# A change to a kernel

A Trainium2 kernel in Tile. Each change is traced through the code before it is run; then its result is given, and at the end why.

## The inputs

From the reference program:

~~~python
D_MODEL = 2048
BATCH = 1
SEQ = 512
DEPTH = 2
HEAD_DIM = 128
H_FOX = 6
H_DSA = 6
H_MEM = 4
D_FOX = H_FOX * HEAD_DIM
D_DSA = H_DSA * HEAD_DIM
D_MEMG = H_MEM * HEAD_DIM
D_MIX = D_FOX + D_DSA + D_MEMG
IDX_HEADS = 16
IDX_DIM = 64
INDEX_TOPK = 256
N_MEM = 256
Q_BLOCK = 128
ROPE_THETA = 10000.0
LN_EPS = 1e-5
ALPHA = (2 * DEPTH) ** 0.25
BETA = (8 * DEPTH) ** -0.25
NEG = -1e30
SPLITS = (
    D_FOX, D_FOX, D_FOX, D_FOX, H_FOX,
    D_DSA, D_DSA, D_DSA, D_DSA,
    IDX_HEADS * IDX_DIM, IDX_DIM, IDX_HEADS,
    D_MEMG, D_MEMG,
)
N_IN = sum(SPLITS)
kernel_name = "hybrid_fox_dsa_memory_deepnorm"
_drawn_inputs = setup_inputs
def setup_inputs(seed: int = 0) -> dict:
    key = jax.random.key(seed)
    ks = jax.random.split(key, 8)
    x = jax.random.normal(ks[0], (BATCH, SEQ, D_MODEL), jnp.float32)
    mem = jax.random.normal(ks[1], (BATCH, N_MEM, D_MODEL), jnp.float32)
    w_in = jax.random.normal(ks[2], (DEPTH, D_MODEL, N_IN), jnp.float32) * D_MODEL ** -0.5
    b_forget = 3.0 + 0.5 * jax.random.normal(ks[3], (DEPTH, H_FOX), jnp.float32)
    w_mem_kv = jax.random.normal(ks[4], (DEPTH, D_MODEL, 2 * D_MEMG), jnp.float32) * D_MODEL ** -0.5
    w_out = jax.random.normal(ks[5], (DEPTH, D_MIX, D_MODEL), jnp.float32) * (D_MIX ** -0.5) * BETA
    ln_gain = 1.0 + 0.05 * jax.random.normal(ks[6], (DEPTH, D_MODEL), jnp.float32)
    ln_bias = 0.02 * jax.random.normal(ks[7], (DEPTH, D_MODEL), jnp.float32)
    return {"x": x, "mem": mem, "w_in": w_in, "b_forget": b_forget, "w_mem_kv": w_mem_kv,
            "w_out": w_out, "ln_gain": ln_gain, "ln_bias": ln_bias}
def setup_inputs(seed=0):
    import zlib
    import numpy as np
    out = dict(_drawn_inputs(seed))
    spreads = {}
    factors = {'mem': 3.724, 'b_forget': 22.944, 'w_mem_kv': 3.653}
    for name, (base, spread) in spreads.items():
        noise = np.random.default_rng([zlib.crc32(name.encode()), seed]).standard_normal(out[name].shape)
        drawn = base * np.exp(spread * noise) if base else spread * noise
        out[name] = __import__('jax').numpy.asarray(drawn.astype(out[name].dtype))
    for name, factor in factors.items():
        out[name] = (out[name] * factor).astype(out[name].dtype)
    return out
~~~

## The kernel

This version passes the check below. Parts that the changes do not touch are left out, as marked.

~~~python
import math
import sys
from contextlib import ExitStack
import numpy as np
import concourse.bass as bass
import concourse.tile as tile
from concourse import mybir
from concourse._compat import with_exitstack
# ... lines 9 to 14 stand in the diff
P = 128
DM = 2048
SEQ = 512
NMEM = 256
DEPTH = 2
KT = DM // P
HD = 128
H_FOX, H_DSA, H_MEM = 6, 6, 4
NH = H_FOX + H_DSA + H_MEM
IDX_HEADS, IDX_DIM = 16, 64
TOPK = 128
# ... lines 26 to 30 left out
SCALE = HD ** -0.5
# ... lines 32 to 35 left out
FQ, FK, FV, FG, FL = 0, 768, 1536, 2304, 3072
DQ, DK, DV, DG = 3078, 3846, 4614, 5382
IQ, IK, IW, MQ, MG = 6150, 7174, 7238, 7254, 7766
# ... lines 39 to 42 left out
HEADS = (("f", 0), ("f", 1), ("d", 0), ("f", 4), ("d", 1), ("f", 2), ("f", 5), ("d", 2), ("f", 3),
# ... lines 44 to 49 left out
COUNTED = ("ck", "bt", "pr", "qh", "ql", "vraw", "tanh", "vh", "vl", "pthl", "y", "rope", "kmem", "vmem",
           "pm", "pth", "ptl", "yh", "yl")
def head_number(key):
    return key[1] + {"f": 0, "d": H_FOX, "m": H_FOX + H_DSA}[key[0]]
HEAD_GROUPS = tuple(tuple(head_number(k) for k in HEADS[i:i + 4]) for i in (0, 4, 8))
OUT_GROUPS = (*HEAD_GROUPS[:2], (12, 13, 14, 15), HEAD_GROUPS[2])
ORDER = [n for g in OUT_GROUPS for n in g]
PRODUCTS = {
    "P1": ("a", "A11", (0, 0), ((0, 0, 1), (0, 1, -1))),
    "P7": ("a", "S3", "T3", ((1, 1, -1),)),
    "Q4": ("a", "A22", "T4", ((1, 0, 1),)),
    "P2": ("b", "A12", (1, 0), ((0, 0, 1),)),
    "Q6": ("c", "S2", "T2", ((1, 0, -1),)),
    "Q5": ("c", "S1", "T1", ((1, 1, 1),)),
    "Q3": ("c", "S4", (1, 1), ((0, 1, 1),)),
}
# ... lines 66 to 72 stand in the diff
VAL_SECOND = (("Q5", 0), ("Q5", 1), ("Q3", 0), ("Q3", 1))
VAL_CHAIN = {"P1": "d", "P7": "a", "Q6": "a", "Q4": "a", "P2": "d", "Q5": "c", "Q3": "c"}
VAL_OPENS = ("P1", "P7", "Q5")
VAL_ENDS = ("Q4", "P2", "Q3")
GROWN = {"Q6": ("P7", (0, 0)), "Q4": ("Q6", (1, 0))}
PAIRED = {"T1": ((0, 0), (0, 1)), "T3": ((0, 1), (1, 1))}
def layer_chunks(l):
    out = [("small", l, 0, None)]
    for j in range(8):
        out.append(("iq", l, j, IQ + j * P))
    out += [("val", l, j, g) for j in range(2 * PAIRS) for g in range(4)]
    start = {"fq": FQ, "fk": FK, "dq": DQ, "dk": DK}
    out += [(c, l, h, start[c] + h * HD) for c, h in HEAD_CHUNKS]
# ... lines 86 to 89 left out
def all_chunks():
    out = []
    for l in range(DEPTH):
        out += [("mv", l, 0, g) for g in range(4)]
        out += [("mk", l, j, j * HD) for j in range(H_MEM)]
        out += layer_chunks(l)
    return out
def stream():
# ... lines 98 to 100 left out
    def product(kind, l, name, pair, gs=(0, 1)):
        right = PRODUCTS[name][2]
        for g in gs:
            at = lambda step: where[kind, l, 2 * pair + step[1], 2 * step[0] + g]
            if name in GROWN and (kind == "val" or name == "Q4"):
                of, step = GROWN[name]
                src = ("grown", (of, at(step)))
            elif kind == "val" and right in PAIRED and pair >= IN_DRAM:
                src = ("pair", tuple(at(step) for step in PAIRED[right]))
            elif isinstance(right, str):
                src = ("sum", (kind, l, right, pair, g))
            else:
                src = ("wall", at(right))
            out.append(({"val": "vs"}.get(kind, kind), l, (name, pair), g, src))
    for i, c in enumerate(wall):
        kind, l, j = c[:3]
        if kind == "out":
            if c == ("out", l, 0, 0):
                for name, pair in OUT_ORDER:
                    product("out", l, name, pair)
        elif kind == "val":
            if c == ("val", l, 0, 0):
                for order in (VAL_FIRST, VAL_SECOND):
                    for pair in range(PAIRS):
                        for name, g in order:
                            product("val", l, name, pair, (g,))
        else:
# ... lines 128 to 138 stand in the diff
    c[64:96] = np.tile(np.arange(IW, IW + 16), 2)
    c[96:128] = np.resize(np.arange(FL, FL + H_FOX), 32)
    return c
class Clock:
    def __init__(self):
        self.at = {"PE": 0.0, "ACT": 0.0, "DVE": 0.0, "POOL": 0.0}
        self.floor = 0.0
    def charge(self, eng, op, args, kw):
        if eng == "PE":
            n = args[0].shape[-1]
# ... lines 149 to 152 left out
            self.at["PE"] += took
# ... lines 154 to 156 left out
        else:
            some = [a for a in (*args[:2], kw.get("out")) if hasattr(a, "shape")]
            n = max(int(np.prod(a.shape[1:])) for a in some)
            if eng == "ACT":
                took = 0.00086 * n + (0.28 if kw.get("accum_out") is not None else 0.08)
                if not isinstance(kw.get("scale", 1.0), float):
                    took += 0.1
            elif eng == "DVE" and op == "tensor_scalar":
                took = 0.0007 * n + 0.07
            elif eng == "DVE":
# ... lines 167 to 171 left out
        self.at[eng] = max(self.at[eng], self.at["PE"], self.floor) + took
class Metered:
    def __init__(self, clock, eng, name):
        self.clock, self.eng, self.name = clock, eng, name
    def __getattr__(self, op):
        f = getattr(self.eng, op)
        def call(*args, **kw):
            self.clock.charge(self.name, op, args, kw)
            return f(*args, **kw)
        return call
class Engines:
    def __init__(self, nc, clock):
        self.sync = nc.sync
        self.tensor = Metered(clock, nc.tensor, "PE")
        self.vector = Metered(clock, nc.vector, "DVE")
        self.scalar = Metered(clock, nc.scalar, "ACT")
        self.gpsimd = Metered(clock, nc.gpsimd, "POOL")
# ... lines 189 to 202 left out
):
    clock = Clock()
    nc = Engines(tc.nc, clock)
    consts = ctx.enter_context(tc.tile_pool(name="consts", bufs=1))
# ... lines 207 to 211 left out
    dram = ctx.enter_context(tc.tile_pool(name="dram", bufs=1, space=bass.MemoryType.DRAM))
# ... lines 213 to 218 left out
    def slot(name, dt=F32, w=512):
        t = slots.tile([P, w], dt, tag="s", name=uid(name))
        if name in COUNTED:
            out_now.append(t)
        return t
# ... lines 224 to 228 left out
    def bank(name):
        return psum.tile([P, 512], F32, tag="b", name=uid(name))
# ... lines 231 to 234 left out
        clock.floor = clock.at["ACT"]
        split_lo(src, hi, lo)
        clock.floor = 0.0
    def split_hi(src, hi):
        nc.scalar.activation(hi, src, AF.Copy)
    def split_lo(src, hi, lo):
        nc.vector.tensor_tensor(lo, src, hi.bitcast(F32), op=ALU.subtract)
    def product(ps, a, b, start, stop, more=False):
        (ah, al), (bh, bl) = a, b
        nc.tensor.matmul(ps, ah, bh, start=start, stop=False, skip_group_check=more)
        nc.tensor.matmul(ps, ah, bl, start=False, stop=False, skip_group_check=more)
        nc.tensor.matmul(ps, al, bh, start=False, stop=stop, skip_group_check=more)
# ... lines 247 to 251 left out
    for i, (kind, l, j, g, (how, key)) in enumerate(chunks):
        if how == "grown":
            of = place[kind, l, (key[0], j[1]), g]
# ... lines 255 to 295 left out
    def grow_w(n):
        i, h = divmod(n, 2)
        if i in grows:
            to = grows[i]
# ... lines 300 to 308 left out
    def make_w(i, h):
        to = makes[i]
        of, lender = lends[to]
# ... lines 312 to 363 left out
    held = {i for pair in lends.values() for i in pair}
# ... lines 365 to 371 left out
        hi, lo = slot("memh", F32R), slot("meml", F32R)
# ... lines 373 to 379 left out
    def split_x(k):
        hi, lo = slot("xh", F32R), slot("xl", F32R)
        x = x_raw.pop(k)
# ... lines 383 to 391 left out
    ident = consts.tile([P, P], F32, name="ident")
    make_identity(tc.nc, ident)
    warm = psum.tile([P, 512], F32, tag="b", name="warm")
    for n in range(18):
        nc.tensor.transpose(warm[:, (n % 4) * P:(n % 4 + 1) * P], ident, ident)
    mhalf = consts.tile([P, 1], F32, name="mhalf")
    nc.gpsimd.memset(mhalf, -0.5)
    tabs = consts.tile([P, 2, SEQ], F32, name="tabs")
# ... lines 400 to 402 left out
    def load_tables():
        nc.sync.dma_start(bfc[96:96 + H_FOX, :], bf_in)
        nc.sync.dma_start(gcol.rearrange("p a b -> p (a b)"), gcol_in)
        nc.sync.dma_start(tabs.rearrange("p a b -> p (a b)"), tabs_in[:, :2 * SEQ])
    index_tabs = []
    def load_index_tables():
        for c in (2, 3):
            index_tabs.append(slot("tab"))
            nc.sync.dma_start(index_tabs[-1], tabs_in[:, c * SEQ:(c + 1) * SEQ])
# ... lines 412 to 415 left out
    def pool_waits():
        mark, seen = small("mark", 1), small("seen", 1)
        nc.vector.tensor_copy(mark, mhalf)
        nc.gpsimd.tensor_tensor(seen, mark, mhalf, op=ALU.mult)
    SUM_STEPS = {"T1": ((0, 0), (0, 1)), "T3": ((0, 1), (1, 1)), "T2": ("T1", (1, 1)),
                 "T4": ("T2", (1, 0))}
    def block(kind, l, pair, g, step):
        return wall[where[kind, l, 2 * pair + step[1], 2 * step[0] + g]]
    def add_weights(key, src):
        nc.gpsimd.dma_start(sums[key], src, accum_op=ALU.add, max_dma_last_dim=4 * DM)
    def weight_sums(kind, l, names, pairs, some=(0, 1)):
        for name in names:
            for n in some:
                step = SUM_STEPS[name][n]
                for pair in pairs:
                    for g in range(2):
                        key = (kind, l, name, pair, g)
                        if isinstance(step, str):
                            src = sums[kind, l, step, pair, g]
                        else:
                            src = block(kind, l, pair, g, step)
# ... lines 437 to 440 left out
                        else:
                            sums[key] = dram.tile([P, DM], F32, name=uid("sum"))
                            nc.gpsimd.dma_start(sums[key], src)
                        yield
    def paced(gen, steps=PACE):
        n = 0
        for _ in gen:
            n += 1
            while now[1] in ("kv", "second"):
                yield 1
            yield {"heads": 1, "out": 3, "index": 1 + n % 2}.get(now[1], steps)
    def value_sums(l):
        for name in ("T3", "T1"):
            for n in range(2):
                yield from weight_sums("val", l, (name,), range(IN_DRAM), (n,))
    def all_sums():
        for l in range(DEPTH):
            yield from paced(value_sums(l))
            yield from paced(weight_sums("out", l, ("T3", "T1", "T2"), range(2)))
# ... lines 460 to 466 stand in the diff
    active = []
    now = (0, "index")
    def begin(gen, wait=0, last=False, whole=False, but=None):
        active.append([wait, gen, last, whole, but])
    def tick(kind=None, half=False):
        for a in sorted(active, key=lambda a: a[2]):
            if half and a[3] or kind and a[4] == kind:
                continue
            if a[0] > 0:
                a[0] -= 1
# ... lines 477 to 481 left out
    def run_all():
        assert not flows
# ... lines 484 to 486 left out
    banks = {"held": 0, "main": 0}
    ahead = {"PE": 0.2, "ACT": 0.15, "DVE": 0.12, "POOL": 0.3}
    def flow(gen, age=None, due=1e9):
        f = [0.0, gen, None, 0, None, clock.at["PE"] if age is None else age, due]
# ... lines 491 to 493 left out
    def step_flow(f):
        eng = f[2]
        clock.floor = f[0]
        banks["held"] += f[3]
# ... lines 498 to 502 left out
        clock.floor = 0.0
        done = clock.at[eng] + ahead[eng] if eng else clock.at["PE"]
# ... lines 505 to 508 left out
    def free(n, eng):
        banks["held"] -= n
        freed.extend([clock.at[eng] + 0.1] * n)
    def fits(f, room):
        eng, t = f[2], clock.at["PE"]
        if f[4] is not None and not f[4]():
            return False
        if eng == "PE":
            return f[0] <= t and f[3] <= room
        return f[0] <= max(t, clock.at[eng]) and clock.at[eng] <= t + (SOON if now[1] == "heads" else LATER)
    def advance():
        while flows:
            t = clock.at["PE"]
            freed[:] = [x for x in freed if x > t]
            room = 8 - banks["main"] - banks["held"] - len(freed)
# ... lines 524 to 527 left out
    def drain(done):
        start = clock.at["PE"]
        while not done():
            advance()
            if not done():
                clock.at["PE"] += 0.2
            assert clock.at["PE"] < start + 100
    def finish_flow(f):
        f[6] = 0.0
        drain(lambda: f not in flows)
    gates, qs, ks = {}, {}, {}
    ys, left = {}, {}
# ... lines 540 to 553 stand in the diff
        kh, i, e = at // 8, at % 8 // 2, at % 2
        g = gates.pop(key)
        for t in range(2):
            if (kh, t, i) not in ys:
                ys[kh, t, i] = slot("y")
            c = slice(t * 256, (t + 1) * 256)
            nc.vector.scalar_tensor_tensor(ys[kh, t, i][:, e * 256:(e + 1) * 256], po[:, c], 0.5,
                                           g[:, c], op0=ALU.mult, op1=ALU.mult)
        free(1, "DVE")
        heads_done.append(n)
    def keep(*moves):
        for to, t in moves:
            nc.sync.dma_start(to, t.bitcast(F32))
        yield 1
    def keep_values(l, m, part, t):
        c = slice((2 * m + part) * HD, (2 * m + part + 1) * HD)
# ... lines 570 to 586 stand in the diff
        for qb in range(4):
            product(ps[qb // 2][:, (qb % 2) * 256:(qb % 2 + 1) * 256],
                    tuple(a[:, qb * P:(qb + 1) * P] for a in q), k2, True, True)
        yield "DVE",
        nm, sums, rec = small("nm", 4), small("sums", 4), small("rec", 4)
        for b in range(2):
            nc.vector.tensor_reduce(nm[:, 2 * b:2 * b + 2], ps[b].rearrange("p (a k) -> p a k", a=2),
                                    axis=AX.X, op=ALU.max, negate=True)
        nc.vector.tensor_scalar(nm, nm, SCALE, None, op0=ALU.mult)
        yield "ACT",
        pr = [slot("pm"), slot("pm")]
        for qb in range(4):
            cols = slice((qb % 2) * 256, (qb % 2 + 1) * 256)
            nc.scalar.activation(pr[qb // 2][:, cols], ps[qb // 2][:, cols], AF.Exp,
                                 bias=nm[:, qb:qb + 1], scale=SCALE, accum_out=sums[:, qb:qb + 1])
        free(2, "ACT")
# ... lines 603 to 609 stand in the diff
            cols = slice((qb % 2) * 256, (qb % 2 + 1) * 256)
            nc.vector.tensor_scalar(pr[qb // 2][:, cols], pr[qb // 2][:, cols], rec[:, qb:qb + 1],
                                    None, op0=ALU.mult)
        pt = []
        for m in range(2):
            yield "PE", 1
            tp = bank("ptm")
            for qb in range(4):
                c = (qb % 2) * 256 + m * P
                nc.tensor.transpose(tp[:, qb * P:(qb + 1) * P], pr[qb // 2][:, c:c + P], ident)
            hi, lo = slot("pth", F32R), slot("ptl", F32R)
            yield "ACT",
            split_hi(tp, hi)
            yield "DVE",
            split_lo(tp, hi, lo)
            free(1, "DVE")
            pt.append((hi, lo))
        del pr
        yield from gate(("m", j), ("mg", j), there)
        yield "PE", 1
        po = bank("po")
        for m in range(2):
            c = 2 * m * HD
# ... lines 633 to 657 stand in the diff
        cos_i, sin_i = index_tabs
        c = slice(first, SEQ)
        for a, b, n in QUARTERS[:rows // 32]:
            nc.scalar.activation(t2[a:a + n, c], ps[b:b + n, c], AF.Copy)
        nc.vector.tensor_tensor(t1[:rows, c], ps[:rows, c], cos_i[:rows, c], op=ALU.mult)
        nc.vector.tensor_tensor(t2[:rows, c], t2[:rows, c], sin_i[:rows, c], op=ALU.mult)
        eng.tensor_tensor(t1[:rows, c], t1[:rows, c], t2[:rows, c], op=ALU.subtract)
        return t1
    HALVES = ((0, 64, 64), (64, 0, 64))
    QUARTERS = ((0, 32, 32), (32, 0, 32), (64, 96, 32), (96, 64, 32))
    idx = {}
    forget = {}
    def small_work(l, sm):
        yield 1
        tp = bank("iwt")
        for qb in range(4):
            nc.tensor.transpose(tp[:, qb * P:(qb + 1) * P], sm[:, qb * P:(qb + 1) * P], ident)
        tq = tp.rearrange("p (a b) -> p a b", a=4)
        iw = small("iw", 64, bufs=2)
        nc.scalar.activation(iw.rearrange("p (a b) -> p a b", a=4), tq[:, :, 64:80], AF.Copy,
                             scale=IDX_HEADS ** -0.5)
# ... lines 679 to 682 left out
        nc.vector.scalar_tensor_tensor(e, x, -1.0, x, op0=ALU.mult, op1=ALU.min)
        nc.scalar.activation(e, e, AF.Exp)
        yield 2
        nc.vector.tensor_scalar(d, e, 2.0, None, op0=ALU.add)
        nc.vector.reciprocal(d, d)
        nc.vector.tensor_tensor(s, e, d, op=ALU.mult)
        nc.vector.tensor_tensor(s2, s, s, op=ALU.mult)
        nc.vector.tensor_scalar(q, s2, 1.0 / 17, None, op0=ALU.mult)
        for n in (15, 13, 11, 9, 7, 5, 3):
            nc.vector.scalar_tensor_tensor(q, q, 1.0 / n, s2, op0=ALU.add, op1=ALU.mult)
            if n in (13, 9, 5):
                yield 1
        nc.vector.scalar_tensor_tensor(q, q, 1.0, s, op0=ALU.add, op1=ALU.mult)
        nc.vector.tensor_scalar(x, x, 0.0, None, op0=ALU.min)
        nc.vector.scalar_tensor_tensor(q, q, -2.0, x, op0=ALU.mult, op1=ALU.add)
        yield 2
        tp = bank("lft")
        for qb in range(4):
            nc.tensor.transpose(tp[:H_FOX, qb * P:(qb + 1) * P],
                                q[:, qb * H_FOX:(qb + 1) * H_FOX], ident)
# ... lines 703 to 705 left out
        nc.vector.tensor_tensor_scan(crow[r], ones[r], tp[r], 0.0, op0=ALU.mult, op1=ALU.add)
        nc.gpsimd.dma_start(crow_d[l], crow[r])
        yield 3
        tp = bank("cqt")
        for qb in range(4):
            nc.tensor.transpose(tp[:, qb * H_FOX:(qb + 1) * H_FOX],
                                crow[r, qb * P:(qb + 1) * P], ident[r, r])
        cq = small("cq", w, bufs=2)
        nc.scalar.activation(cq, tp[:, :w], AF.Copy, scale=1 / SCALE)
        forget["cq"] = cq
    cks, biases, bias_at = {}, {}, {}
    def load_ck(l, h):
        cks[h] = slot("ck")
        nc.sync.dma_start(cks[h], bass.AP(tensor=crow_d[l].tensor, offset=crow_d[l].offset + h * SEQ,
                                          ap=[[0, P], [1, SEQ]]))
        flow(forget_bias(h, clock.at["PE"] + 9))
    def forget_bias(h, there):
        yield "POOL", 0, there
        ck = cks.pop(h)
        bt = biases[h] = [slot("bt", w=w) for w in BANK_W]
        for qb in range(4):
            b, off, w = PACK[qb]
            c = qb * H_FOX + h
            nc.gpsimd.tensor_scalar(bt[b][:, off:off + w], ck[:, :w], -1 / SCALE,
                                    forget["cq"][:, c:c + 1], op0=ALU.mult, op1=ALU.add)
            d = bt[b][:, off + w - P:off + w]
            nc.gpsimd.affine_select(out=d, in_=d, compare_op=ALU.is_ge, fill=NEG, base=0,
                                    pattern=[[-1, P]], channel_multiplier=1)
        bias_at[h] = clock.at["POOL"] + ahead["POOL"]
    def index_parts(j, t):
        for e in range(2):
            s = slot("iqs", F32R)
            r, o = (slice(0, 64), slice(64, 128)) if e == 0 else (slice(64, 128), slice(0, 64))
            c = slice(P, SEQ)
            nc.scalar.activation(s[r, c], t[r, c], AF.Copy)
# ... lines 741 to 743 left out
    def index_scores(l):
# ... lines 745 to 747 left out
        for h in range(IDX_HEADS):
            st = idx.pop(("q", h))
            ps = [bank("ix") for _ in range(3)]
# ... lines 751 to 755 left out
            for qb in (1, 2, 3):
                b, off, w = PACK[qb]
                rel = slot("rel", w=w)
                nc.scalar.activation(rel, ps[b][:, off:off + w], AF.Relu, scale=IDX_DIM ** -0.5)
                wq = iw[:, qb * 16 + h:qb * 16 + h + 1]
                a = acc[b][:, off:off + w]
                if h == 0:
                    nc.vector.tensor_scalar(a, rel, wq, None, op0=ALU.mult)
                else:
                    nc.vector.scalar_tensor_tensor(a, rel, wq, a, op0=ALU.mult, op1=ALU.add)
# ... lines 766 to 768 left out
        nc.gpsimd.affine_select(out=a0, in_=a0, compare_op=ALU.is_ge, fill=NEG, base=0,
                                pattern=[[-1, P]], channel_multiplier=1)
        for qb in (1, 2, 3):
            b, off, w = PACK[qb]
            d = acc[b][:, off + w - P:off + w]
            nc.gpsimd.affine_select(out=d, in_=d, compare_op=ALU.is_ge, fill=NEG, base=0,
                                    pattern=[[-1, P]], channel_multiplier=1)
        masks[l] = acc
        del idx["k"]
    def top_keys(l):
        acc = masks[l]
        for qb in (1, 2, 3):
# ... lines 781 to 789 left out
            nc.vector.tensor_scalar(a, a, TAKEN / 2, NEG, op0=ALU.is_gt, op1=ALU.mult)
        chosen.add(l)
    def attend(l, turn_no, kind, h):
        key = (kind, h)
        def ready():
            return (len(started) >= turn_no and len(working) < ACTIVE
                    and enough(R_ATTEND + 3 * (kind == "d")) and key in qs and key in ks and qk_at.get(key, 1e9) <= clock.at["PE"]
                    and (kind == "d" or bias_at.get(h, 1e9) <= clock.at["PE"]))
        n = HEADS.index(key)
        yield "PE", 0, 0.0, ready
# ... lines 800 to 807 stand in the diff
        else:
            assert l in chosen
            bt, pr = masks[l], {}
        q, k = qs.pop(key), ks.pop(key)
        del qk_at[key]
        nm, sums, rec = small("nm", 4), small("sums", 4), small("rec", 4)
        scored, turns, rest = [], [], []
        def scores(b, blocks):
            yield "PE", 1
            ps = bank("s")
            for qb in blocks:
# ... lines 819 to 821 left out
            yield "DVE",
            if kind == "d":
                pr[b] = slot("pr", w=BANK_W[b])
            for qb in blocks:
                _, off, w = PACK[qb]
                c = slice(off, off + w)
                nc.vector.tensor_tensor_reduce(pr[b][:, c], ps[:, c], bt[b][:, c], -SCALE, -TAKEN,
                                               ALU.add, ALU.min, nm[:, qb:qb + 1])
            free(1, "DVE")
            yield "ACT",
            for qb in blocks:
                _, off, w = PACK[qb]
                c = slice(off, off + w)
                nc.scalar.activation(pr[b][:, c], pr[b][:, c], AF.Exp, bias=nm[:, qb:qb + 1],
                                     scale=-1.0, accum_out=sums[:, qb:qb + 1])
            scored.append(clock.at["ACT"] + ahead["ACT"])
        def after(done, n):
            return lambda: len(done) == n and max(done) <= clock.at["PE"]
        for b, blocks in ((2, (3,)), (0, (0, 2)), (1, (1,))):
            flow(scores(b, blocks), age)
        yield "DVE", 0, 0.0, after(scored, 3)
        del q, k
        nc.vector.reciprocal(rec, sums)
        yield "ACT",
        for qb in (3, 1, 0, 2):
            b, off, w = PACK[qb]
            c = slice(off, off + w)
            nc.scalar.activation(pr[b][:, c], pr[b][:, c], AF.Copy, scale=rec[:, qb:qb + 1])
        pt = {}
        def turn(tb, kts):
            yield "PE", 1, clock.at["ACT"] + ahead["ACT"] + 0.3
            tp = bank("pt")
            for kt in kts:
                _, toff = PT_PACK[kt]
                for qb in range(kt, 4):
                    b, off, w = PACK[qb]
                    nc.tensor.transpose(tp[:, toff + (qb - kt) * P:toff + (qb - kt + 1) * P],
                                        pr[b][:, off + kt * P:off + (kt + 1) * P], ident)
# ... lines 860 to 863 left out
            split_hi(tp[:, :w], pt[tb][0])
            yield "DVE",
            split_lo(tp[:, :w], *pt[tb])
            free(1, "DVE")
            turns.append(clock.at["DVE"] + ahead["DVE"])
        def gates_of():
            yield from gate(key, ("g", key), there)
            turns.append(clock.at["DVE"] + ahead["DVE"])
        def values_of():
            yield "ACT", 0, v_there
            v = slot("vh", F32R), slot("vl", F32R)
            t = vraw.pop(("v", key))
            split_hi(t, v[0])
# ... lines 877 to 879 left out
            turns.append(clock.at["POOL"] + ahead["POOL"])
# ... lines 881 to 884 left out
        yield "PE", 1, 0.0, after(turns, 5)
        po, v = bank("po"), rest[0]
        for kt in range(4):
            tb, toff = PT_PACK[kt]
            w = SEQ - kt * P
            product(po[:, kt * P:], tuple(a[:, kt * P:(kt + 1) * P] for a in v),
                    tuple(a[:, toff:toff + w] for a in pt[tb]), kt == 0, kt == 3)
        yield "DVE",
        heads_out(head_number(key), key, po)
        working.remove(key)
    def out_operands():
        def ready():
            return enough(2) and all(n in heads_done for n in ORDER[:8])
        for i in range(4):
            yield "ACT", 0, 0.0, ready
            left["A11", i] = slot("yh", F32R), slot("yl", F32R)
            split_hi(ys[0, 0, i], left["A11", i][0])
            yield "DVE",
            split_lo(ys[0, 0, i], *left["A11", i])
        for i in range(4):
            yield "DVE", 0, 0.0, lambda: now[1] == "out"
            a, b = ys[0, 0, i], ys[0, 1, i]
            nc.vector.tensor_tensor(b, a, b, op=ALU.subtract)
            yield "ACT",
            left["S3", i] = slot("yh", F32R), slot("yl", F32R)
            split_hi(b, left["S3", i][0])
            yield "DVE",
            split_lo(b, *left["S3", i])
        def at(n, i=None):
            return lambda: (now[1] == "out" and place_out[0] >= n
                            and (i is None or all(ORDER[8 + 2 * i + e] in heads_done for e in (0, 1))))
        def operand_steps(name, i, t):
            yield "ACT",
            left[name, i] = slot("yh", F32R), slot("yl", F32R)
            split_hi(t, left[name, i][0])
            yield "DVE",
            split_lo(t, *left[name, i])
        for i in range(4):
            yield "DVE", 0, 0.0, at(2, i)
            t = ys["S2", i] = ys.pop((0, 1, i))
            nc.vector.tensor_tensor(t, t, ys[1, 1, i], op=ALU.add)
            yield from operand_steps("S2", i, t)
        for i in range(4):
            yield "DVE", 0, 0.0, at(4)
            yield from operand_steps("A22", i, ys.pop((1, 1, i)))
        for i in range(4):
            yield "DVE", 0, 0.0, at(5)
            t = ys.pop((0, 0, i))
            nc.vector.tensor_tensor(t, t, ys["S2", i], op=ALU.subtract)
            yield from operand_steps("S1", i, t)
        for i in range(4):
            yield "DVE", 0, 0.0, at(6 + i // 2)
            yield from operand_steps("A12", i, ys[1, 0, i])
            t = ys.pop((1, 0, i))
            nc.vector.tensor_tensor(t, t, ys.pop(("S2", i)), op=ALU.subtract)
            yield from operand_steps("S4", i, t)
    place_out = [0]
    vx, vleft, vraw = {}, {}, {}
    def x_block(t, kh, i, e, part):
        return xT[8 * kh + 2 * i + e][part].bitcast(F32)[:, t * 256:(t + 1) * 256]
    def val_sum(name, i, terms, into=None):
        sums = {t: vx.get((t, i), into) for t, _, _ in terms if isinstance(t, str)}
        dst = vx[name, i] = into or slot("vx")
        for e in range(2):
            d = dst[:, e * 256:(e + 1) * 256]
            halves = [sums[t][:, e * 256:(e + 1) * 256] if isinstance(t, str)
                      else x_block(*t, i, e, h) for t, h, _ in terms]
            acc, signs = halves[0], [op for _, _, op in terms]
            for x, op in zip(halves[1:], signs[1:]):
                nc.vector.tensor_tensor(d, acc, x, op=op)
                acc = d
    def val_hi(name, i):
        hi, lo = vleft[name, i] = slot("vxh", F32R), slot("vxl", F32R)
        nc.scalar.activation(hi, vx[name, i], AF.Copy)
    def val_lo(name, i):
        hi, lo = vleft[name, i]
        t = vx[name, i] if name == "S3" else vx.pop((name, i))
        nc.vector.tensor_tensor(lo, t, hi.bitcast(F32), op=ALU.subtract)
    def first_sum(k, x):
        i, e = divmod(k, 2)
        if i < 4:
            if e == 0:
                vx["S3", i] = slot("vx")
            nc.vector.tensor_tensor(vx["S3", i][:, e * 256:(e + 1) * 256], x[:, 0:256], x[:, 256:512],
                                    op=ALU.subtract)
    def first_operands():
        for i in range(4):
            val_hi("S3", i)
            yield 1
            val_lo("S3", i)
            yield 1
    def val_operands():
        add, sub = ALU.add, ALU.subtract
        a11, a12, a21, a22 = (0, 0), (0, 1), (1, 0), (1, 1)
        for i in range(4):
            val_sum("S2", i, (("S3", 0, add), (a22, 0, add), (a22, 1, add)), vx.pop(("S3", i)))
            yield 1
            hi, lo = vleft["S2", i] = slot("vxh", F32R), slot("vxl", F32R)
            nc.scalar.activation(hi, vx["S2", i], AF.Copy, scale=-1.0)
            yield 1
            nc.vector.scalar_tensor_tensor(lo, vx["S2", i], -1.0, hi.bitcast(F32),
                                           op0=ALU.mult, op1=ALU.subtract)
        yield from wait_for("P7")
        making.append("S1")
        for n in range(9):
            if n < 4:
                val_sum("S1", n, ((a11, 0, add), ("S2", 0, sub), (a11, 1, add)))
            elif n < 8:
                val_sum("S4", n - 4, ((a12, 0, add), ("S2", 0, sub), (a12, 1, add)),
                        vx.pop(("S2", n - 4)))
            yield 1
            if n == 4:
                yield from wait_for("Q6")
# ... lines 998 to 1008 left out
    def val_left(name, i, e, st):
        if name in ("A11", "A12", "A22"):
# ... lines 1011 to 1013 left out
        c = e * 256 + st * P
        return tuple(a[:, c:c + P] for a in vleft[name, i])
    def val_out(name, pair, ps):
        if pair == PAIRS - 1:
            val_done.append(name)
            for k in [k for k in vleft if k[0] == PRODUCTS[name][1]]:
                del vleft[k]
        j = 2 * pair
        for st in range(2):
            m1, m7 = ("M1", pair, st), ("M7", pair, st)
            if name in ("P1", "P7"):
# ... lines 1025 to 1033 stand in the diff
                                               op1=ALU.subtract)
                nc.vector.tensor_tensor(e, e, d, op=ALU.add)
                begin(store_v(d, (j + 1, 2 + st)), 1)
                begin(store_v(e, (j + 1, st)), 1)
# ... lines 1038 to 1048 stand in the diff
        j, st = key
        to = v_d[j][st * P:(st + 1) * P, :]
        if add:
            nc.gpsimd.dma_start(to, t, accum_op=ALU.add)
        else:
            nc.gpsimd.dma_start(to, t)
        yield 1
    def load_head(key, j, c):
        assert all(stored[j, st] == 1 + j % 2 for st in range(4))
        t = vraw[key] = slot("vraw")
# ... lines 1059 to 1084 stand in the diff
        if key[0] == "d":
            yield "DVE",
            yield from rope_parts(ps, to, key)
        else:
            yield "ACT",
            yield from plain_parts(ps, to, key)
        if name == "k":
            qk_at[key] = clock.at["DVE"] + 0.2
    started, working = [], []
    def fetched_head(l, n, key):
        yield "PE", 0, 0.0, lambda: len(started) >= n - 1 and enough(R_LOAD)
# ... lines 1096 to 1098 left out
        yield "PE", 0, qk_there[key], lambda: len(started) >= n - 1 and enough(R_QK)
        yield from qk_head(key)
    def bias_only(l, n, h):
        yield "PE", 0, 0.0, lambda: len(started) >= n - 1 and enough(R_LOAD)
        load_ck(l, h)
    def mem_turn(l, n, j):
        yield "PE", 0, 0.0, lambda: len(started) >= n and enough(R_MEM)
        started.append(("m", j))
        yield from mem_head(l, j)
    def start_heads(l):
        del started[:], working[:]
        for n, key in enumerate(START):
# ... lines 1111 to 1115 left out
            elif key[0] == "f":
# ... lines 1117 to 1123 left out
    def norm_stats(st):
        mv, rs = small("mv", 2, bufs=4), small("rs", 1, bufs=4)
        nc.vector.bn_aggr(mv, stats.pop(st).rearrange("p (a b) -> p a b", a=8))
        nc.vector.tensor_scalar(rs, mv[:, 1:2], LN_EPS, None, op0=ALU.add)
# ... lines 1128 to 1138 left out
    def normalise(st, c, mv, rs):
        nc.vector.tensor_scalar(z[st, c], z[st, c], mv[:, 0:1], rs, op0=ALU.subtract, op1=ALU.mult)
    def next_x():
        def store(st, c):
            nc.gpsimd.dma_start(x1_d[st * P:(st + 1) * P, c * 512:(c + 1) * 512], z.pop((st, c)))
# ... lines 1144 to 1148 left out
        for k in range(KT):
            c, o = divmod(k, 4)
            tp = bank("xt")
            for st in range(4):
                nc.tensor.transpose(tp[:, st * P:(st + 1) * P], z[st, c][:, o * P:(o + 1) * P], ident)
            xf, hi, lo = slot("xf"), slot("xh", F32R), slot("xl", F32R)
            nc.scalar.activation(xf, tp, AF.Identity, bias=gcol[:, 1, k:k + 1],
                                 scale=gcol[:, 0, k:k + 1])
            nc.scalar.activation(hi, xf, AF.Copy)
# ... lines 1158 to 1166 left out
        for st in range(4):
# ... lines 1168 to 1197 left out
    def residual(st, dc, ps, sign=1, c=slice(0, 512), last=False):
        t = z[st, dc][:, c]
        op = ALU.add if sign > 0 else ALU.subtract
        if (st, dc) not in terms:
            terms[st, dc] = True
            nc.vector.scalar_tensor_tensor(t, t, ALPHA, ps, op0=ALU.mult, op1=op)
# ... lines 1204 to 1215 left out
    def finish(st):
        mv, rs = norm_stats(st)
        nmr = small("nmr", 1)
        nc.vector.tensor_scalar(nmr, mv[:, 0:1], rs, -1.0, op0=ALU.mult, op1=ALU.mult)
        for c in range(4):
            yield 1
            t = z.pop((st, c))
            nc.scalar.activation(t, t, AF.Identity, bias=nmr, scale=rs)
            nc.vector.tensor_tensor(t, t, rows["g", c], op=ALU.mult)
            nc.gpsimd.dma_start(out[st * P:(st + 1) * P, c * 512:(c + 1) * 512], t,
                                accum_op=ALU.add)
    def finish_at_once(st):
        mv, rs = norm_stats(st)
        t = [z.pop((st, c)) for c in range(4)]
        for n in range(6):
            if n < 4:
                nc.vector.scalar_tensor_tensor(t[n], t[n], mv[:, 0:1], rows["g", n],
                                               op0=ALU.subtract, op1=ALU.mult)
            if n > 1:
                c = n - 2
                nc.vector.scalar_tensor_tensor(t[c], t[c], rs, rows["b", c], op0=ALU.mult,
                                               op1=ALU.add)
# ... lines 1238 to 1242 left out
    def rows_product(ps, st, some, start, stop, more=False, c=slice(0, 512)):
# ... lines 1244 to 1250 left out
    for i, (kind, l, j, col, _) in enumerate(chunks):
        late = last_half(i)
        if kind == "out":
            step = OUT_ORDER.index(j)
            name, pair = j
            drain(lambda: (PRODUCTS[name][1], 2 * col + 1) in left)
            chain, aname, _, targets = PRODUCTS[name]
            opens = name in ("P1", "P2", "Q6")
            if col == 0:
                if opens:
                    chains[chain, pair] = [bank("z"), bank("z")]
                zs = chains[chain, pair]
                for st, dc in RES_LOADS.get(step, ()):
                    load_res(l, st, dc)
                place_out[0] = step
        elif kind == "vs":
            name, pair = j
            aname = PRODUCTS[name][1]
            opens = name in VAL_OPENS
# ... lines 1270 to 1275 stand in the diff
                out_ps = {m: bank("v") for m in range(2)}
        else:
            ps = bank("c")
            if (kind, j) in HEAD_CHUNKS:
                banks["held"] += 1
        for h in range(2):
            n = 2 * i + h
            grow_w(n + 2)
            if i > 0:
                late_half = i > 8 and i + 2 < len(chunks) and chunks[i + 2][4][0] != "pair"
                if late_half:
                    load_w(i + 2, 2, (h,))
                elif h == 0:
                    load_w(i + 2)
            if h == 0 and i > 0:
# ... lines 1291 to 1293 left out
                elif i == 7:
# ... lines 1295 to 1298 left out
            if n in splits:
                finish_flow(splits.pop(n))
            if h == 0 and (kind, j) == HEAD_CHUNKS[-1]:
                flow(out_operands())
            if (kind, j) in HEAD_CHUNKS:
                splits[n + 3] = flow(split_steps(n + 3), 1e9, clock.at["PE"] + DUE)
# ... lines 1305 to 1309 left out
            if kind == "out" and late:
                for e, w in enumerate(parts[n]):
                    kept.append((left[aname, 2 * col + h], e, w))
                    rows_product(zs[0], 0, kept[-1:], len(kept) == 1, h == col == e == 1, not opens)
                if h == col == 1:
                    residual(0, (2, 3)[name == "Q3"], zs[0], last=True)
                if len(kept) == 16:
# ... lines 1317 to 1319 left out
                    for c in (0, 256):
                        ps = bank("z")
# ... lines 1322 to 1325 left out
            elif kind == "out":
                for st in range(2):
                    for e in range(2):
                        r = slice(e * 256 + st * P, e * 256 + (st + 1) * P)
                        product(zs[st], tuple(a[:, r] for a in left[aname, 2 * col + h]),
# ... lines 1331 to 1334 left out
            elif kind == "vs":
# ... lines 1336 to 1341 left out
            elif kind == "mv":
# ... lines 1343 to 1349 left out
            elif kind == "mk":
# ... lines 1351 to 1356 left out
            else:
                cols = slice(P if kind == "iq" else 0, SEQ)
# ... lines 1359 to 1384 left out
        elif (kind, j) in HEAD_CHUNKS:
# ... lines 1386 to 1493 left out
        np.asarray(a) for a in (x, mem, w_in, b_forget, w_mem_kv, w_out, ln_gain, ln_bias))
# ... lines 1495 to 1534 left out
~~~

## The check

Each version is built for the chip and then run in the instruction-level simulator with its race detector on. The run must end, and the outputs must be finite and agree with the reference within bounds. A version can fail by a data race, a semaphore race, a deadlock, NaN or inf, wrong values, a read of memory that it has not written, or a refusal by the build. The simulator fills memory that was never written with NaN and refuses most reads of bytes that still belong to an earlier tile. Tile gives a tile its slot at its first write; tiles of one tag take their slots in the order in which the code first writes them, while other ready work may be reordered; a deadlock over slots is found when the kernel is built.

## Change 1, to the kernel above

~~~diff
--- before.py
+++ after.py
@@ -9,6 +9,7 @@
 from concourse.masks import make_identity
 F32 = mybir.dt.float32
 F32R = mybir.dt.float32r
+U16 = mybir.dt.uint16
 AF = mybir.ActivationFunctionType
 ALU = mybir.AluOpType
 AX = mybir.AxisListType
@@ -66,7 +67,9 @@
 OUT_ORDER = (("P1", 0), ("P1", 1), ("P7", 0), ("P7", 1), ("Q6", 0), ("Q6", 1), ("Q4", 0), ("Q4", 1),
              ("Q5", 0), ("Q5", 1), ("P2", 0), ("Q3", 0), ("P2", 1), ("Q3", 1))
 PAIRS = 6
-MEMQ, FOXQ, DSAQ, VALUES, GATES = 0, 2, 4, 6, 9
+MEMQ, MEMG = 0, 1
+QK = {"f": (2, 4), "d": (6, 8)}
+VALUES, GATES = (3, 5, 7), (10, 9, 11)
 IN_DRAM = 1
 VAL_FIRST = (("P1", 0), ("P1", 1), ("P7", 0), ("P7", 1), ("P2", 0), ("Q6", 0), ("Q6", 1), ("P2", 1),
              ("Q4", 0), ("Q4", 1))
@@ -128,11 +131,12 @@
             out.append((*c, ("wall", i)))
     return out
 def value_columns(j):
-    c = [np.arange(b, b + 4 * HD) for b in (MQ, MG, FQ, FK, DQ, DK)]
-    for starts in ({"f": FV, "d": DV}, {"f": FG, "d": DG}):
-        c += [np.arange(HD) + starts[k] + h * HD for k, h in HEADS]
-    c = np.concatenate(c)
-    return c[j * 512:(j + 1) * 512]
+    four = {MEMQ: MQ, MEMG: MG, QK["f"][0]: FQ, QK["f"][1]: FK, QK["d"][0]: DQ, QK["d"][1]: DK}
+    if j in four:
+        return np.arange(four[j], four[j] + 4 * HD)
+    blocks, starts = (VALUES, {"f": FV, "d": DV}) if j in VALUES else (GATES, {"f": FG, "d": DG})
+    n = 4 * blocks.index(j)
+    return np.concatenate([np.arange(HD) + starts[k] + h * HD for k, h in HEADS[n:n + 4]])
 def small_columns():
     c = np.zeros(P, np.int64)
     c[0:64] = np.arange(IK, IK + 64)
@@ -460,7 +464,9 @@
             while l + 1 < DEPTH and now[0] == l:
                 yield 1
     crow_d = [dram.tile([H_FOX, SEQ], F32, name=f"crow{l}") for l in range(DEPTH)]
-    v_d = {j: dram.tile([SEQ, 512], F32, name=f"v{j}") for j in range(2 * PAIRS)}
+    v_d = {j: dram.tile([SEQ, 512], F32, name=f"v{j}") for j in range(1, 2 * PAIRS, 2)}
+    vt_d = {j: dram.tile([4, 2 * SEQ, HD], U16, name=f"vt{j}") for j in range(2 * PAIRS)
+            if j not in VALUES}
     x1_d = dram.tile([SEQ, DM], F32, name="x1")
     km_d = [[dram.tile([P, 512], F32, name=f"km{l}{j}") for j in range(H_MEM)] for l in range(DEPTH)]
     vm_d = [dram.tile([H_MEM, P, 512], F32, name=f"vm{l}") for l in range(DEPTH)]
@@ -540,14 +546,11 @@
     heads_done = []
     masks, chosen, making = {}, set(), []
     def gate(key, of, there):
-        yield "PE", 1, there
-        ps = turned(of, "gt")
-        yield "ACT",
-        t = slot("tanh")
-        nc.scalar.activation(t, ps, AF.Tanh, scale=0.5)
+        yield "ACT", 0, there
+        g, t = vraw.pop(of), slot("tanh")
+        nc.scalar.activation(t, g, AF.Tanh, scale=0.5)
         yield "DVE",
-        nc.vector.scalar_tensor_tensor(t, t, 1.0, ps, op0=ALU.add, op1=ALU.mult)
-        free(1, "DVE")
+        nc.vector.scalar_tensor_tensor(t, t, 1.0, g, op0=ALU.add, op1=ALU.mult)
         gates[key] = t
     def heads_out(n, key, po):
         at = ORDER.index(n)
@@ -570,17 +573,16 @@
         begin(keep((vm_d[l].rearrange("h p c -> p h c")[:, :, c],
                     t.rearrange("p (h c) -> p h c", h=H_MEM))), 4)
     def mem_head(l, j):
-        there = load_head(("mq", j), MEMQ, j)
+        there = load_turned(("mq", j), MEMQ, j)
         km = slot("kmem", F32R)
         nc.sync.dma_start(km.bitcast(F32), km_d[l][j])
-        yield "PE", 1, there + 3
-        tp = turned(("mq", j), "qk")
+        yield "ACT", 0, there + 3
+        tp = vraw.pop(("mq", j))
         q = slot("qh", F32R), slot("ql", F32R)
-        yield "ACT",
         split_hi(tp, q[0])
         yield "DVE",
         split_lo(tp, *q)
-        free(1, "DVE")
+        del tp
         yield "PE", 2
         k2 = (km[:, 0:256], km[:, 256:512])
         ps = [bank("sm"), bank("sm")]
@@ -603,7 +605,7 @@
         del km, k2, q
         vm = slot("vmem", F32R)
         nc.sync.dma_start(vm.bitcast(F32), vm_d[l][j])
-        there = load_head(("mg", j), MEMQ + 1, j)
+        there = load_turned(("mg", j), MEMG, j)
         yield "DVE",
         nc.vector.reciprocal(rec, sums)
         for qb in range(4):
@@ -633,25 +635,27 @@
             product(po, (vm[:, c:c + HD], vm[:, c + HD:c + 2 * HD]), pt[m], m == 0, m == 1)
         yield "DVE",
         heads_out(H_FOX + H_DSA + j, ("m", j), po)
-    def rope_parts(ps, to, key):
+    def rope_parts(ps, to, key, held=True):
         t1, t2 = slot("rope"), slot("rope")
         nc.vector.tensor_tensor(t1, ps, cos_d, op=ALU.mult)
         for a, b, n in HALVES:
             nc.vector.tensor_tensor(t2[a:a + n], ps[b:b + n], sin_d[b:b + n], op=ALU.mult)
         nc.vector.tensor_tensor(t1, t1, t2, op=ALU.add)
-        free(1, "DVE")
+        if held:
+            free(1, "DVE")
         yield "ACT",
         hi, lo = slot("qh", F32R), slot("ql", F32R)
         split_hi(t1, hi)
         yield "DVE",
         split_lo(t1, hi, lo)
         to[key] = (hi, lo)
-    def plain_parts(ps, to, key):
+    def plain_parts(ps, to, key, held=True):
         hi, lo = slot("qh", F32R), slot("ql", F32R)
         split_hi(ps, hi)
         yield "DVE",
         split_lo(ps, hi, lo)
-        free(1, "DVE")
+        if held:
+            free(1, "DVE")
         to[key] = (hi, lo)
     def index_rope(ps, rows, first, eng):
         t1, t2 = slot("rope"), slot("rope")
@@ -800,8 +804,8 @@
         age = clock.at["PE"]
         started.append(key)
         working.append(key)
-        there = load_head(("g", key), GATES + n // 4, n % 4)
-        v_there = load_head(("v", key), VALUES + n // 4, n % 4)
+        there = load_turned(("g", key), GATES[n // 4], n % 4)
+        v_there = load_head(("v", key), VALUES[n // 4], n % 4)
         if kind == "f":
             bt = pr = biases.pop(h)
             del bias_at[h]
@@ -1025,9 +1029,7 @@
                 d = vraw[m1 if name == "P1" else m7] = slot("vraw")
                 nc.scalar.activation(d, ps[st], AF.Copy)
             elif name == "P2":
-                d = slot("vraw")
-                nc.scalar.activation(d, ps[st], AF.Copy)
-                begin(store_v(d, (j, st)), 1)
+                begin(store_turned(halves(ps[st]), (j, st)), 1)
             elif name == "Q6":
                 d, e = slot("vraw"), vraw.pop(m7)
                 nc.vector.scalar_tensor_tensor(d, ps[st], -1.0, vraw[m1], op0=ALU.mult,
@@ -1038,11 +1040,21 @@
             elif name == "Q4":
                 d = vraw.pop(m1)
                 nc.vector.tensor_tensor(d, d, ps[st], op=ALU.add)
-                begin(store_v(d, (j, 2 + st)), 1)
-            else:
+                begin(store_sum(d, (j, 2 + st)), 1)
+            elif j + 1 in VALUES:
                 d = slot("vraw")
                 nc.scalar.activation(d, ps[st], AF.Copy)
                 begin(store_v(d, (j + 1, st + 2 * (name == "Q5")), True), 1)
+            else:
+                d = vraw.pop(("base", st))
+                nc.vector.tensor_tensor(d, d, ps[st], op=ALU.add)
+                begin(store_sum(d, (j + 1, st + 2 * (name == "Q5"))))
+    def load_base(name, pair):
+        for st in range(2):
+            r = st + 2 * (name == "Q5")
+            assert stored[2 * pair + 1, r] == 1
+            t = vraw["base", st] = slot("vraw")
+            nc.sync.dma_start(t, v_d[2 * pair + 1][r * P:(r + 1) * P, :])
     stored = {}
     def store_v(t, key, add=False):
         stored[key] = stored.get(key, 0) + 1
@@ -1059,26 +1071,37 @@
         nc.sync.dma_start(t.rearrange("p (s c) -> p s c", s=4),
                           v_d[j].rearrange("(s p) c -> p s c", s=4)[:, :, c * HD:(c + 1) * HD])
         return clock.at["PE"] + 9
-    def turned(key, name):
-        t = vraw.pop(key)
-        tp = bank(name)
-        for st in range(4):
-            nc.tensor.transpose(tp[:, st * P:(st + 1) * P], t[:, st * P:(st + 1) * P], ident)
-        return tp
+    def halves(t):
+        u = slot("halves", U16, 1024)
+        nc.scalar.activation(u.rearrange("p (h e c) -> p h e c", h=4, e=2),
+                             t.bitcast(U16).rearrange("p (h c e) -> p h e c", h=4, e=2), AF.Copy)
+        return u
+    def store_turned(u, key):
+        stored[key] = stored.get(key, 0) + 1
+        j, st = key
+        to = vt_d[j].rearrange("h (s e) c -> s h e c", e=2)[st * P:(st + 1) * P]
+        nc.gpsimd.dma_start(to.rearrange("s h e c -> s h (e c)"),
+                            u.rearrange("p (h w) -> p h w", h=4))
+        yield 1
+    def store_sum(d, key):
+        u = halves(d)
+        del d
+        yield 1
+        yield from store_turned(u, key)
+    def load_turned(key, j, c):
+        assert all(stored[j, st] == 1 + j % 2 for st in range(4))
+        t = vraw[key] = slot("vraw")
+        nc.sync.dma_start_transpose(t.bitcast(U16).rearrange("p (a r) -> p a r", a=1), vt_d[j][c])
+        return clock.at["PE"] + 9
     qk_at, qk_there = {}, {}
     def load_qk(key):
         for e in range(2):
-            qk_there[key] = load_head(("qk"[e], key), (FOXQ if key[0] == "f" else DSAQ) + e, key[1])
+            qk_there[key] = load_turned(("qk"[e], key), QK[key[0]][e], key[1])
     def qk_head(key):
         for name, to in (("q", qs), ("k", ks)):
-            yield "PE", 1, qk_there[key]
-            t = turned((name, key), "qk")
-            if key[0] == "d":
-                yield "DVE",
-                yield from rope_parts(t, to, key)
-            else:
-                yield "ACT",
-                yield from plain_parts(t, to, key)
+            rope = key[0] == "d"
+            yield "DVE" if rope else "ACT", 0, qk_there[key]
+            yield from (rope_parts if rope else plain_parts)(vraw.pop((name, key)), to, key, False)
         qk_at[key] = clock.at["DVE"] + 0.2
     def chunk_parts(key, name, ps):
         to = qs if name == "q" else ks
@@ -1270,6 +1293,8 @@
             if col == 0:
                 if opens:
                     chains[VAL_CHAIN[name], pair] = [bank("v"), bank("v")]
+                if name in ("Q5", "Q3") and 2 * pair + 1 not in VALUES:
+                    load_base(name, pair)
             zs = chains[VAL_CHAIN[name], pair]
         elif kind == "mv":
             if col == 0:
~~~

### Trace

1. The hunks in order.
   - `U16` is added.
   - `MEMQ`, `MEMG`, `QK`, `VALUES`, `GATES` renumber the twelve 512-column blocks, and `value_columns` follows.
   - `v_d` keeps only odd blocks. `vt_d` adds U16 DRAM tiles [4, 1024, 128] for the non-value blocks.
   - `gate` loses its PE turn and its bank.
   - `mem_head` loads turned data, with one bank less.
   - `rope_parts` and `plain_parts` gain `held`.
   - `attend` indexes the new tuples.
   - `val_out` changes for P2, Q4, Q5 and Q3. `load_base` is new.
   - `turned` goes. `halves`, `store_turned`, `store_sum` and `load_turned` come, all on tag "s".
   - `load_qk` and `qk_head` follow.
   - The main loop calls `load_base`.

2. Block numbers. Used: 0, 1, (2, 4), (6, 8), (3, 5, 7), (10, 9, 11). That is each of 0..11 once. `value_columns(3)` gives `blocks.index(3)` = 0, hence HEADS[0:4]. `value_columns(9)` gives index 1, HEADS[4:8]. `value_columns(11)` gives HEADS[8:12]. `attend` with n = 5 reads `GATES[1]` = 9 and `VALUES[1]` = 5, column 1, and both blocks hold HEADS[5] there. Block 4 holds FK heads 0..3, and `QK["f"][1]` = 4 with `key[1]` picks that head. The numbering agrees.

3. Does every store have a DRAM tile? `v_d` has 1, 3, 5, 7, 9, 11. `vt_d` has 0, 1, 2, 4, 6, 8, 9, 10, 11. P2 and Q4 write (j, ·) with j even, and no even block is in `VALUES`. Q6 writes `v_d[j + 1]`, odd. Q5 and Q3 with pair 1, 2, 3 give j+1 = 3, 5, 7 and accumulate as before. Pairs 0, 4, 5 give 1, 9, 11 and use `vt_d`. `load_head` is left only for `VALUES`. Every key exists.

4. Layout, with numbers. `halves` reads a [128, 512] fp32 tile as 1024 U16 words, word 2(h·128+c)+e, and writes word h·256+e·128+c. An ACTIVATE computes in fp32, and integers up to 65535 are exact there, so Copy keeps the bits. The PSUM source for P2 is a 2-byte read at element alignment, which the Trainium skill's PSUM page allows for ScalarE. The output is SBUF, so the narrow PSUM write rule is not touched. Each side has three free dims, and the slot is 1024·2 = 2048 bytes, the same as 512·4.

5. `store_turned`. `vt_d[j]` viewed as "s h e c" has row 2s+e. For st = 3, s runs 384..511, rows 768..1023, the last row being in bounds. (e c) is contiguous, 256 words, and matches `w` = 256 in `u`. So vt[h][2s+e][c] holds half e of v[s, 128h+c].

6. `load_turned`. The source [1024, 128] U16 turned is [128, 1024], word 2s+e in partition c. The low half comes first, so the fp32 at (c, s) is v[s, c]: feature on partitions, sequence on the free axis, which is what `turned` gave. It is issued on `nc.sync`, the destination is SBUF, elements are 2 bytes, and rows and partitions are multiples of 16. The skill's DMA page names bf16 and fp16 as 2-byte examples. It does not say how a builder treats uint16 or the middle dim of size 1, so that remains a small doubt.

7. Can two transpose streams overlap? All printed transposes go through `nc.sync`, one stream, and Tile serialises transpose streams anyway. The stores and accumulates on gpsimd are plain DMAs, so none of them forms a second stream.

8. The base value. Q6 puts d at rows 2+st and e at rows st of `v_d[j+1]`. Formerly Q5 added onto 2+st and Q3 onto st by an accumulating DMA. `load_base("Q5", 0)` reads r = 2, 3, and `load_base("Q3", 0)` reads r = 0, 1. Then `d + ps[st]` goes to the same row of `vt_d`. The sum is the same up to fp32 order. All of VAL_FIRST for six pairs precedes VAL_SECOND, so the Q6 store of pair 0 is long issued. For pair 5, Q4 and five pairs of Q5/Q3 lie between. `stored == 1` holds.

9. Can `vraw["base", st]` be overwritten? Q5 loads at col 0, and Q3 loads at its own col 0, after Q5's col 1. Q5 and Q3 share chain "c", and Q3 adds into the bank that Q5's `val_out` reads, so that read has to be issued before Q3's matmuls. The call itself is in left-out lines 1386-1493. On the printed structure the pop comes before the next load.

10. Counts. An odd turned block: `store_v` gives 1, `store_turned` gives 2. Even: 1. `load_turned` asks 1 + j%2. For Q5 and Q3 `store_sum` counts on its second tick, as `store_v` with a wait of one tick did before; for Q4, begun with a wait of 1, it counts one tick later. Only pair 5's block 11 is late, and it serves HEADS[8:12], needed well on. Block 1, for the memory heads, is pair 0. The asserts hold on the printed order.

11. Bank bookkeeping. `gate`, `mem_head` and `qk_head` each drop a "PE", 1 request together with their `free(1, ...)`. `chunk_parts` calls with `held=True` and keeps its free. `yield "DVE" if rope else "ACT", 0, ...` parses as a triple. No count goes negative.

12. New operands on DVE. `rope_parts` formerly read PSUM. Now `ps[b:b+n]` is SBUF beside `sin_d[b:b+n]`, both starting at partition 0 or both at 64, so the two-quadrant condition is not met. The full-width multiply starts both at 0. `gate` reads `t` and `g` at 0. ScalarE reads SBUF. All legal.

13. DRAM and slot reuse. A `vt_d` load follows four gpsimd stores, and layer 1 rewrites after layer 0's loads. These are Tile tiles accessed through their own APs, so read-after-write and write-after-read get semaphores. `halves` as a local list in `val_sum` hides nothing used there.

14. Space over slots. `load_base` holds two "s" tiles for two chunks where earlier they were taken at the end, and each sum takes a `halves` slot before its d dies. In exchange, P2 takes one `halves` tile per strip instead of a `vraw`. The bufs count and `enough` are left out, so the total cannot be formed. A base tile's reader needs only PE and its own load, and its `halves` slot waits on older users, so no cycle is visible unless the ring is nearly full.

15. Weighing. Layout, row ranges, counters, quadrants and bank counts close. What remains is slot pressure in the second value pass and the builder's acceptance of the U16 transpose. The riskiest new access is the transposing load of `vt_d[j][c]`, closed by `store_turned`'s row 2s+e and the tracked DRAM tile. The forecast is a pass.

Verdict before the run: it passes the check (chance of passing: 75 in 100).

### Result

The version read memory that it had not written, or went out of bounds.

~~~text
RuntimeError: Attempt to read data for sbuf tensor yl_1620_7591 (id: 1418) accessed memory that's potentially conflicting with
  - xl_155_744 (line 224, id: 158)
~~~

## Trying a fix

The message says that a read of `yl_1620_7591` touched bytes that still belonged to `xl_155_744`: the low half of an output operand was read before being written. `out_operands` enters the pair in `left` in the ACT step, beside `split_hi`. `split_lo` follows only in the later DVE step. The main loop's `drain(lambda: (PRODUCTS[name][1], 2 * col + 1) in left)` can stop between the two, and `product` then reads `lo` first. This order was always open; removing PE turns and adding `halves` copies likely moved the modelled clocks into it. The key must appear after `split_lo`. Publishing there serves every reader, at all three printed places. `del hi, lo` drops only the long-lived generator's own names; `left` still holds the tiles. `vleft` is entered early too.

~~~diff
--- before.py
+++ after.py
@@ -902,8 +902,10 @@
         for i in range(4):
             yield "ACT", 0, 0.0, ready
-            left["A11", i] = slot("yh", F32R), slot("yl", F32R)
-            split_hi(ys[0, 0, i], left["A11", i][0])
+            hi, lo = slot("yh", F32R), slot("yl", F32R)
+            split_hi(ys[0, 0, i], hi)
             yield "DVE",
-            split_lo(ys[0, 0, i], *left["A11", i])
+            split_lo(ys[0, 0, i], hi, lo)
+            left["A11", i] = hi, lo
+            del hi, lo
         for i in range(4):
             yield "DVE", 0, 0.0, lambda: now[1] == "out"
@@ -911,8 +913,10 @@
             nc.vector.tensor_tensor(b, a, b, op=ALU.subtract)
             yield "ACT",
-            left["S3", i] = slot("yh", F32R), slot("yl", F32R)
-            split_hi(b, left["S3", i][0])
+            hi, lo = slot("yh", F32R), slot("yl", F32R)
+            split_hi(b, hi)
             yield "DVE",
-            split_lo(b, *left["S3", i])
+            split_lo(b, hi, lo)
+            left["S3", i] = hi, lo
+            del hi, lo
         def at(n, i=None):
             return lambda: (now[1] == "out" and place_out[0] >= n
@@ -920,8 +924,9 @@
         def operand_steps(name, i, t):
             yield "ACT",
-            left[name, i] = slot("yh", F32R), slot("yl", F32R)
-            split_hi(t, left[name, i][0])
+            hi, lo = slot("yh", F32R), slot("yl", F32R)
+            split_hi(t, hi)
             yield "DVE",
-            split_lo(t, *left[name, i])
+            split_lo(t, hi, lo)
+            left[name, i] = hi, lo
         for i in range(4):
             yield "DVE", 0, 0.0, at(2, i)
~~~

`drain` can now end only after `split_lo` of the last operand that a product needs, and the generator makes operands in order, so each `yl` is written before its matmul reads it. The DVE step has no condition of its own, so the wait ends. The number of tiles is unchanged, though a drain may shift later flows. A slot deadlock, or wrong values hidden behind this read, remain the main risks. Chance of passing: 80 in 100.

The patched version passed the check.

The pass bears out that publishing the key after `split_lo` removes the refused read. It was not run on a chip. It does not show which operand was hit, nor what moved the timing. Parts of `step_flow` and `advance` are left out, so that `drain` can stop between the two steps is read from its printed condition. The patch cures the fault without giving up part of the change. The only wait that it brings over the refused order is the one that the product needs, for the write of its low half; tracing of products may fall later. The three hunks and `del hi, lo` were not tested singly. `val_hi` publishes `vleft` before `val_lo` and deserves the same check.

## Why change 1 failed

A product may be traced only after both halves of its operand have been written in the trace, because Tile orders accesses as traced. The rule comes from the code and the refusal. Before the change only the pacing of the flows put `split_lo` first; no dependency did. A chip would be harmed too: the matmul would multiply by stale bytes, and the late write would only follow it.

The trace in hindsight. No step visited `out_operands` or the `drain` in the out branch. Step 11 came nearest. It checked that each "PE", 1 request went together with its `free(1, ...)` and ended "No count goes negative". It weighed the removal of steps by the bank count alone. But `fits` and `advance` decide from `clock.at` and the free banks when a step is traced, so the removal can move later flow steps against the main loop.

Whether the gap is hit under the new timing could not be computed by hand, but that it was open could be seen in the printed lines.

Step 15 placed the remaining risk in slot pressure and the U16 transpose, and forecast a pass. Neither is what the message reports, and the patched version passed with both left as they were. The run showed no second fault. The layout, block-number and row arithmetic of steps 2 to 5 recounts correctly.

To carry over. When a change removes or adds steps in a kernel whose instruction order follows a modelled clock, check every presence test such as `in left`, even in code that the diff leaves alone: where nothing else holds the reader back until the tiles are written in the trace, the key must be published only after their last write.
